# A change to a kernel

A Trainium2 kernel in Tile. Each change is traced through the code before it is run; then its result is given, and at the end why.

## The inputs

From the reference program:

~~~python
D_MODEL = 2048
BATCH = 1
SEQ = 256
DEPTH = 2
PLE_DIM = 256
D_FF = 4 * D_MODEL
EPS = 1e-6
SB_HEADS = 8
SB_HEAD_DIM = D_MODEL // (2 * SB_HEADS)
SB_BLOCK = 128
SB_W = SB_HEADS * SB_HEAD_DIM
GLA_HEADS = 8
GLA_DV = D_MODEL // (2 * GLA_HEADS)
GLA_DK = GLA_DV // 2
GLA_GATE_RANK = 16
GLA_TAU = 16.0
GLA_CHUNK = 64
GLA_K = GLA_HEADS * GLA_DK
GLA_V = GLA_HEADS * GLA_DV
AB_SPLITS = [SB_W, 2 * SB_W, 3 * SB_W, 3 * SB_W + GLA_K, 3 * SB_W + 2 * GLA_K,
             3 * SB_W + 2 * GLA_K + GLA_V, 3 * SB_W + 2 * GLA_K + GLA_V + GLA_GATE_RANK]
AB_IN = 3 * SB_W + 2 * GLA_K + 2 * GLA_V + GLA_GATE_RANK
AB_OUT = SB_W + GLA_V
SSD_INNER = 2 * D_MODEL
SSD_HEAD_DIM = 64
SSD_HEADS = SSD_INNER // SSD_HEAD_DIM
SSD_GROUPS = 8
SSD_STATE = 128
SSD_CONV = 4
SSD_CHUNK = 128
SSD_BC = SSD_GROUPS * SSD_STATE
SSD_CONV_DIM = SSD_INNER + 2 * SSD_BC
SSD_IN = SSD_INNER + SSD_CONV_DIM + SSD_HEADS
kernel_name = "hybrid_stickbreak_gla_ssd_block"
F32 = jnp.float32
~~~

The reference program's inputs, by name, type and shape:

~~~text
x: float32 [1, 256, 2048]
p: float32 [2, 1, 256, 256]
norm_mix: float32 [2, 2048]
norm_mlp: float32 [2, 2048]
ab_w_in: float32 [1, 2048, 6160]
ab_w_gate_up: float32 [1, 16, 512]
ab_b_gate: float32 [1, 512]
ab_gla_norm: float32 [1, 128]
ab_w_out: float32 [1, 2048, 2048]
ssd_w_in: float32 [1, 2048, 10304]
ssd_conv_w: float32 [1, 4, 6144]
ssd_conv_b: float32 [1, 6144]
ssd_dt_bias: float32 [1, 64]
ssd_a_log: float32 [1, 64]
ssd_d: float32 [1, 64]
ssd_norm: float32 [1, 4096]
ssd_w_out: float32 [1, 4096, 2048]
mlp_w_up: float32 [2, 2048, 8192]
mlp_w_down: float32 [2, 8192, 2048]
ple_w_proj: float32 [2, 256, 2048]
ple_w_gate: float32 [2, 2048, 2048]
final_norm: float32 [2048]
~~~

## The kernel

This version passes the check below. Parts that the changes do not touch are left out, as marked.

~~~python
from contextlib import ExitStack
import concourse.bass as bass
import concourse.tile as tile
from concourse import mybir
from concourse.masks import make_identity
from concourse._compat import with_exitstack
F32 = mybir.dt.float32
F32R = mybir.dt.float32r
I32 = mybir.dt.int32
AF = mybir.ActivationFunctionType
ALU = mybir.AluOpType
PSUM = bass.MemoryType.PSUM
DRAM = bass.MemoryType.DRAM
P = 128
T = 256
D = 2048
KT = D // P
# ... lines 18 to 23 stand in the diff
    tc: tile.TileContext,
    x_rows: bass.AP,
    xT: bass.AP,
    pT: bass.AP,
    gains: bass.AP,
    final_gain: bass.AP,
    ab_in: bass.AP,
    ab_glr: bass.AP,
    gate_up: bass.AP,
    b_gate: bass.AP,
    gla_norm: bass.AP,
    ab_out: bass.AP,
# ... lines 36 to 40 left out
    ssd_out: bass.AP,
    mlp_up: bass.AP,
    mlp_down: bass.AP,
# ... lines 44 to 46 left out
):
    nc = tc.nc
    keep = ctx.enter_context(tc.tile_pool(name="keep", bufs=1))
    pages = ctx.enter_context(tc.tile_pool(name="pages", bufs=12))
    wts = ctx.enter_context(tc.tile_pool(name="wts", bufs=3))
    ev = ctx.enter_context(tc.tile_pool(name="ev", bufs=3))
    ev.tile([P, 136], F32, tag="spare", name="spare", bufs=1)
    dram = ctx.enter_context(tc.tile_pool(name="dram", bufs=1, space=DRAM))
    acc_ps = ctx.enter_context(tc.tile_pool(name="acc_ps", bufs=5, space=PSUM))
    sm_ps = ctx.enter_context(tc.tile_pool(name="sm_ps", bufs=3, space=PSUM))
    def small_ps(cols=512, name="sm"):
        return sm_ps.tile([P, cols], F32, tag="sm", name=name, padded_shape=[P, 512])
# ... lines 59 to 69 left out
    nc.scalar.copy(out=warm, in_=one_col)
# ... lines 71 to 74 left out
    more = [None]
    def split_weights(src_raw, cols, pool=None):
        pool = pool or wts
        hi = pool.tile([P, cols], F32R, tag="whi", name="whi", padded_shape=[P, 1024])
        lo = pool.tile([P, cols], F32R, tag="wlo", name="wlo", padded_shape=[P, 1024])
        nc.scalar.copy(out=hi, in_=src_raw)
        nc.vector.tensor_tensor(out=lo, in0=src_raw, in1=hi.bitcast(F32), op=ALU.subtract)
        return hi, lo
    halve = [True]
    def load_block(src, cols=2048):
        raw = wts.tile([P, cols], F32, tag="wraw", name="wraw", padded_shape=[P, 2048])
        if halve.pop() if halve else False:
            nc.sync.dma_start(raw[:, : cols // 2], src[:, : cols // 2])
            nc.sync.dma_start(raw[:, cols // 2 :], src[:, cols // 2 :])
        else:
            nc.sync.dma_start(raw, src)
        return raw
    def split_into(x_tile, value, g=None):
        hi, lo = x_tile[:, 0:T], x_tile[:, T : 2 * T]
        if g is None:
# ... lines 95 to 99 left out
    def feature_major(blocks, kb_n, xt, evac, width=4, kts=4, evac_group=None):
        for grp, srcs in enumerate(blocks):
            banks = [acc_ps.tile([P, 512], F32, tag="acc", name=f"acc{n}") for n in range(width)]
            cols = kts * width * P
# ... lines 104 to 106 left out
            for kb in range(kb_n):
                raw = load_block(srcs[kb], cols)
# ... lines 109 to 128 left out
    def narrow_major(src, cn, xt, evac, pool):
        raw = pool.tile([P, KT, cn], F32, name="nraw")
        nc.sync.dma_start(raw, src)
        both = pool.tile([P, KT, 2, cn], F32R, name="wboth")
        nc.scalar.copy(out=both[:, :, 0, :], in_=raw)
        nc.vector.tensor_tensor(out=both[:, :, 1, :], in0=raw, in1=both[:, :, 0, :].bitcast(F32), op=ALU.subtract)
        bank = acc_ps.tile([P, 512], F32, tag="acc", name="accn")
# ... lines 136 to 141 left out
    def add_parts(dst, bank, cn, scale=None):
        right = ev.tile([P, T], F32, tag="right", name="right")
        low = ev.tile([P, T], F32, tag="right", name="low")
        nc.scalar.copy(out=right[:cn], in_=bank[:cn, T : 2 * T])
        nc.scalar.copy(out=low[:cn], in_=bank[cn : 2 * cn, 0:T])
# ... lines 147 to 150 left out
    def token_major(blocks, kb_n, xt, evac, kts=4, apart=False):
        for grp, srcs in enumerate(blocks):
            banks = [acc_ps.tile([P, 512], F32, tag="acc", name=f"acct{n}") for n in range(2)]
            for kb in range(kb_n):
                raw = load_block(srcs[kb], kts * 512)
                halves = [(c0, n) for c0 in range(0, kts, 2) for n in range(2)]
                if apart and kb == kb_n - 1:
                    halves.sort(key=lambda half: half[1])
                parts = {}
                for c0, n in halves:
                    if c0 not in parts:
                        parts[c0] = split_weights(raw[:, c0 * 512 : (c0 + 2) * 512], 1024)
                    hi, lo = parts[c0]
                    for j in range(2):
                        k = kb * kts + c0 + j
                        xh = xt(k)[:, n * P : (n + 1) * P]
                        xl = xt(k)[:, T + n * P : T + (n + 1) * P]
                        wh, wl = hi[:, j * 512 : (j + 1) * 512], lo[:, j * 512 : (j + 1) * 512]
                        nc.tensor.matmul(banks[n], lhsT=xh, rhs=wh, start=(k == 0), stop=False, skip_group_check=True)
                        nc.tensor.matmul(banks[n], lhsT=xh, rhs=wl, start=False, stop=False, skip_group_check=True)
                        nc.tensor.matmul(banks[n], lhsT=xl, rhs=wh, start=False,
                                         stop=(k == kb_n * kts - 1), skip_group_check=True)
                yield
            for n in range(2):
                evac(grp, n, banks[n])
            yield
    def add_halves(dst, bank, rows=P, scale=None):
        right = ev.tile([P, T], F32, tag="right", name="right")
        nc.scalar.copy(out=right[:rows], in_=bank[:rows, T : 2 * T])
        nc.vector.tensor_tensor(out=dst, in0=bank[:rows, 0:T], in1=right[:rows], op=ALU.add)
        if scale is not None:
            nc.vector.tensor_tensor(out=dst, in0=dst, in1=scale, op=ALU.mult)
    def gate_silu(dst, half):
        th = ev.tile([P, T], F32, tag="s", name="th")
        nc.scalar.activation(th, half, AF.Tanh)
        nc.vector.scalar_tensor_tensor(out=dst, in0=th, scalar=1.0, in1=half, op0=ALU.add, op1=ALU.mult)
    def square_acc(first, value, eng=None):
        if first:
            nc.scalar.activation(sq_acc, value, AF.Square)
        else:
            sq = ev.tile([P, T], F32, tag="s", name="sq")
            nc.scalar.activation(sq, value, AF.Square)
# ... lines 193 to 198 left out
    def rstd_cols(ms, n, name):
        v = ev.tile([P, 2], F32, tag="v", name="ms_eps")
        nc.vector.tensor_scalar(out=v, in0=ms, scalar1=1.0 / n, scalar2=EPS, op0=ALU.mult, op1=ALU.add)
        r = ev.tile([P, 2], F32, tag="r_col", name=name)
        root = ev.tile([P, 2], F32, tag="root", name="root")
        sqrt.append(nc.scalar.activation(root, v, AF.Sqrt))
# ... lines 205 to 207 left out
    def h_rstd(name, squared=False):
        ms = ev.tile([P, 2], F32, tag="ms", name="ms")
        nc.vector.tensor_reduce(out=ms, in_=ssq, op=ALU.add, axis=mybir.AxisListType.X)
        r = rstd_cols(ms, D, name)
        if not squared:
            return r
        r2 = ev.tile([P, 2], F32, tag="r2_col", name="r2_col")
        nc.vector.tensor_tensor(out=r2, in0=r, in1=r, op=ALU.mult)
        return r2
    def rstd_rows(r):
        diag = ev.tile([P, T], F32, tag="s", name="diag")
# ... lines 219 to 222 left out
        row = small_ps(T, "r_row")
        for c in range(2):
            cs = slice(c * P, (c + 1) * P)
            nc.tensor.matmul(row[:, cs], lhsT=ones, rhs=diag[:, cs], start=(c == 0), stop=(c == 1), skip_group_check=True)
        nc.scalar.copy(out=rstd, in_=row)
        yield
    def square_rows(t, g):
        junk = ev.tile([P, 512], F32, tag="row", name="junk")
        nc.scalar.activation(junk, h[:, t, g * 512 : (g + 1) * 512], AF.Square, accum_out=ssq[:, t, g : g + 1])
    def page(shape, name, dt=F32):
        return pages.tile(shape, dt, tag="pg", name=name, padded_shape=[P, 2048] if len(shape) == 2 else None)
    def operand(n, name):
        pg = [page([P, 4, 512], f"{name}{i}", F32R) for i in range(n)]
        return lambda k, whole=False: pg[k // 4] if whole else pg[k // 4][:, k % 4, :]
# ... lines 237 to 252 stand in the diff
            nc.gpsimd.tensor_tensor(out=hn, in0=raw[k // 8][:, k % 8, :], in1=rstd, op=ALU.mult)
            split_into(x(k), hn, gain[:, which, k : k + 1])
            if (k + 1) % step == 0:
                yield
    def grid(ap, groups, kb_n):
        return [[ap[g * kb_n + kb] for kb in range(kb_n)] for g in groups]
    def ple_operand(i):
        pin = page([P, 2, T], "pin")
        nc.sync.dma_start(pin, pT[i])
# ... lines 262 to 265 left out
    def run(main):
        for _ in main:
            pass
    carry = []
    def pace(main, sides, last=True):
        n = 0
        sides.extend([None, every, gen] for _, every, gen in carry)
        carry.clear()
        for _ in main:
            n += 1
            for side in list(sides):
                if side[0] is None:
                    side[0] = n
                if n >= side[0] and (n - side[0]) % side[1] == 0 and next(side[2], sides) is sides:
                    sides.remove(side)
        if not last:
            carry.extend(sides)
# ... lines 283 to 302 stand in the diff
        if seven:
            last.update({b: seven[-1] for b in (0, 4, 5, 6)})
        for b in (1, 2, 3):
            last[b] = 7
        begun = set()
        def product(b, m, a, w, end):
            if b not in banks:
                if b in home:
                    banks[b] = acc_ps.tile([P, 512], F32, tag="acc", name=f"q{b}")
                else:
                    banks[b] = small_ps(512, f"q{b}")
            (ah, al), (wh, wl) = a, w
            nc.tensor.matmul(banks[b], lhsT=ah, rhs=wh, start=b not in begun, stop=False, skip_group_check=True)
            nc.tensor.matmul(banks[b], lhsT=ah, rhs=wl, start=False, stop=False, skip_group_check=True)
            nc.tensor.matmul(banks[b], lhsT=al, rhs=wh, start=False, stop=end and last[b] == m, skip_group_check=True)
            begun.add(b)
        def tokens(k, t):
            return xt(k)[:, t * P : (t + 1) * P], xt(k)[:, T + t * P : T + (t + 1) * P]
        def part(hi, lo, j):
            return hi[:, j * 512 : (j + 1) * 512], lo[:, j * 512 : (j + 1) * 512]
        for m in range(8):
            raw = load_block(src(m))
            a11, a12, a21, a22 = (tokens(2 * m + kk, t) for t in range(2) for kk in range(2))
            if m in seven:
                tt = more[0].tile([P, 2048], F32, tag="wsum", name="wsum", bufs=1)
                nc.vector.tensor_tensor(out=tt[:, 0:512], in0=raw[:, 0:512], in1=raw[:, 512:1024], op=ALU.subtract)
                nc.vector.tensor_tensor(out=tt[:, 512:1024], in0=raw[:, 1024:1536], in1=raw[:, 0:512], op=ALU.subtract)
                nc.vector.tensor_tensor(out=tt[:, 1024:1536], in0=raw[:, 1024:1536], in1=tt[:, 0:512], op=ALU.subtract)
                nc.vector.tensor_tensor(out=tt[:, 1536:2048], in0=raw[:, 1536:2048], in1=tt[:, 1024:1536], op=ALU.subtract)
                s1, s2, s3, s4 = ((ss[m][:, e * P : (e + 1) * P], ss[m][:, 512 + e * P : 512 + (e + 1) * P]) for e in range(4))
                hi, lo = split_weights(raw[:, 1024:2048], 1024)
                product(1, m, a12, part(hi, lo, 1), True)
                product(2, m, s4, part(hi, lo, 0), True)
                hi, lo = split_weights(raw[:, 512:1024], 512, more[0])
                product(0, m, a11, part(hi, lo, 0), True)
# ... lines 338 to 340 left out
                hi, lo = split_weights(tt[:, 1024:2048], 1024, more[0])
                product(5, m, s2, part(hi, lo, 0), True)
                product(3, m, a22, part(hi, lo, 1), True)
            else:
                hi, lo = split_weights(raw[:, 0:1024], 1024)
                product(2, m, a11, part(hi, lo, 0), False)
                product(1, m, a11, part(hi, lo, 1), False)
                product(7, m, a21, part(hi, lo, 0), False)
                product(3, m, a21, part(hi, lo, 1), False)
                hi, lo = split_weights(raw[:, 1024:2048], 1024, more[0])
                product(2, m, a12, part(hi, lo, 0), True)
                product(7, m, a22, part(hi, lo, 0), True)
                product(1, m, a12, part(hi, lo, 1), True)
                product(3, m, a22, part(hi, lo, 1), True)
            if seven and m == seven[-1]:
                evac(0)
# ... lines 357 to 362 stand in the diff
            hid, sums = [None], {}
            more[0] = tmp
            def up(q):
                hid[0] = operand(4, f"hid{q}_")
                def evac(grp, banks):
                    t4 = tmp.tile([P, 4, T], F32, tag="t4", name="t4")
                    for n in range(4):
                        add_halves(t4[:, n, :], banks[n])
                    nc.vector.scalar_tensor_tensor(out=t4, in0=t4, scalar=0.0, in1=t4, op0=ALU.max, op1=ALU.mult)
                    pg = hid[0](4 * grp, True)
                    nc.scalar.copy(out=pg[:, :, 0:T], in_=t4)
                    nc.vector.tensor_tensor(out=pg[:, :, T : 2 * T], in0=t4, in1=pg[:, :, 0:T].bitcast(F32), op=ALU.subtract)
                    m = 2 * grp + 1
                    if m in SEVEN:
                        a11, a21, a12, a22 = (t4[:, 2 + kk, t * P : (t + 1) * P] for kk in range(2) for t in range(2))
                        e = ev.tile([P, 4, P], F32, tag="row", name="s4")
                        nc.vector.tensor_tensor(out=e[:, 0, :], in0=a21, in1=a22, op=ALU.add)
                        nc.vector.tensor_tensor(out=e[:, 1, :], in0=e[:, 0, :], in1=a11, op=ALU.subtract)
                        nc.vector.tensor_tensor(out=e[:, 2, :], in0=a11, in1=a21, op=ALU.subtract)
                        nc.vector.tensor_tensor(out=e[:, 3, :], in0=a12, in1=e[:, 1, :], op=ALU.subtract)
                        if grp % 2 == 0:
                            sums["pg"] = page([P, 2, 1024], "ss", F32R)
                        sums[m] = sums["pg"][:, grp % 2, :]
                        ef = e.rearrange("p e t -> p (e t)")
                        nc.scalar.copy(out=sums[m][:, 0:512], in_=ef)
                        nc.vector.tensor_tensor(out=sums[m][:, 512:1024], in0=ef, in1=sums[m][:, 0:512].bitcast(F32), op=ALU.subtract)
                pace(feature_major(grid(mlp_up[i], range(4 * q, 4 * q + 4), 4), 4, x, None, evac_group=evac), [])
            def down(q, nxt=None):
                sides = []
                def main():
# ... lines 393 to 419 stand in the diff
                            add(0, 0, banks[1])
                            add(0, 1, banks[2])
                            if nxt is None:
                                yield
                            add(1, 0, banks[3])
                            add(1, 1, banks[7])
                            yield
                            if nxt is not None:
                                for g in (2 * nu, 2 * nu + 1):
# ... lines 429 to 435 stand in the diff
                if q == 0:
                    r2.append(h_rstd("r_mlp", squared=True))
                if q == MLP_Q - 1:
                    nxt = new_x()
                    px = ple_operand(i)
                down(q, nxt if q == MLP_Q - 1 else None)
        return nxt, px
    def ple(i, x, px):
        last = i == 1
        nxt = None if last else new_x()
        raw = None if last else [page([P, 8, T], f"hT{m}") for m in range(2)]
        pps = page([P, 2, 2, 512], "pp")
        sides = []
        if last:
# ... lines 450 to 452 left out
        def main():
            for g in range(4):
                pp = pps[:, g % 2]
                def evac_pp(_, t, bank):
                    nc.scalar.copy(out=pp[:, t, :], in_=bank)
                def evac(_, t, bank):
                    cs = slice(g * 512, (g + 1) * 512)
                    e = ev.tile([P, 512], F32, tag="row", name="e_pg")
                    sig = nc.scalar.activation(e, bank, AF.Sigmoid)
                    if last and g == 3 and t == 1:
                        with tc.issue_after(sig.ins):
                            nc.scalar.preload_act_table_set("sqrt_and_others")
                    nc.vector.tensor_tensor(out=e, in0=e, in1=pp[:, t, :], op=ALU.mult)
                    nc.vector.tensor_tensor(out=h[:, t, cs], in0=h[:, t, cs], in1=e, op=ALU.add)
                    square_rows(t, g)
                    if last:
                        nc.vector.tensor_tensor(out=hg[t][:, cs], in0=h[:, t, cs], in1=fg[:, cs], op=ALU.mult)
                yield from token_major([[ple_proj[i, g]]], 1, lambda k: px[:, k, :], evac_pp, kts=2)
                yield from token_major(grid(ple_gate[i], [g], 4), 4, x, evac, apart=last and g == 3)
                if not last:
                    sides.append([None, 1, hand_on(g, nxt, 1, raw)])
        pace(main(), sides, last=last)
        if last:
            r = h_rstd("r_out")
            for t, c in ((0, 0), (1, 0), (0, 1), (1, 1)):
                part = hg[t][:, c * 1024 : (c + 1) * 1024]
                if t == 0 and c == 0:
                    nc.scalar.activation(part, part, AF.Copy, scale=r[:, t : t + 1])
# ... lines 481 to 483 left out
        return nxt, raw
    def sb_head(hh, q, k, v, o_tile, tmp, neg_tri, neg_ones):
        z = small_ps(512, "z")
# ... lines 487 to 489 left out
        e = tmp.tile([P, 384], F32, tag="sb_e", name="sb_e")
        nc.scalar.activation(e, z[:, 0:384], AF.Abs)
        nc.scalar.activation(e, e, AF.Exp, scale=-1.0)
        nc.scalar.activation(e, e, AF.Ln, bias=1.0)
        sp = tmp.tile([P, 384], F32, tag="sb_sp", name="sb_sp")
# ... lines 495 to 501 left out
        w = tmp.tile([P, 384], F32, tag="sb_e", name="sb_w")
# ... lines 503 to 514 left out
        live, gens = [], list(gens)
# ... lines 516 to 520 left out
    def mixer1(xu, raw):
        with tc.tile_pool(name="mix1", bufs=1) as mid, tc.tile_pool(name="mix1t", bufs=2) as tmp:
# ... lines 523 to 541 left out
            def dt_steps(work):
# ... lines 543 to 565 left out
                tp = small_ps(T, "dt_tp")
# ... lines 567 to 588 left out
            def group(g, bt, ct, xs):
                hs = slice(8 * g, 8 * g + 8)
# ... lines 591 to 623 left out
                for c in range(2):
                    tp = small_ps(512, "xs_tp")
# ... lines 626 to 671 left out
            def fm(nb, evac, xt=x):
                return feature_major(grid(ssd_in, nb, 4), 4, xt, evac)
            def norm_x():
                r = h_rstd("r_mix")
                yield from rstd_rows(r)
                yield from normalize(x, raw, 1, 1)
            sides = [[2, 1, norm_x()]]
            bc, xs, sz, todo = {}, {}, {}, []
            def evac_bc(half, which):
                def evac(n, bank):
                    if n == 0 and which == 0:
                        bc[half] = page([P, 8, T], f"bc{half}")
                    todo.append((bc[half][:, 4 * which + n, :], 32 + 8 * which + 4 * half + n,
                                 conv_in(bank, rstd if half == 0 else None)))
                    if n == 3:
                        sides.append([None, 1, conv_silu(todo[-4:])])
                return evac
            def evac_x(g):
                def evac(n, bank):
                    if n == 0:
                        xs[g] = tmp.tile([P, 4, T], F32, tag="xs", name="xs")
                    todo.append((xs[g][:, n, :], 4 * g + n, conv_in(bank, None if g else rstd)))
                    if n == 3:
                        sides.append([None, 1, conv_silu(todo[-4:])])
                return evac
            def evac_z(g):
                def evac(n, bank):
                    if n == 0 and g % 2 == 0:
                        sz[g // 2] = page([P, 8, T], f"sz{g // 2}")
                    right = ev.tile([P, T], F32, tag="right", name="right")
                    nc.scalar.activation(right, bank[:, T : 2 * T], AF.Copy, scale=0.5)
                    nc.vector.scalar_tensor_tensor(out=sz[g // 2][:, 4 * (g % 2) + n, :], in0=bank[:, 0:T], scalar=0.5,
                                                   in1=right, op0=ALU.mult, op1=ALU.add)
                return evac
            y_x = {}
            def split_y(lo, hi):
                for n in range(lo, hi):
                    if n % 4 == 0:
                        y_x[n // 4] = page([P, 4, 512], f"yx{n // 4}", F32R)
                    split_into(y_x[n // 4][:, n % 4, :], y_of(n), ch[:, 1, n : n + 1])
                    if n % 2:
                        yield
            def main():
                for g in range(8):
                    half = g // 4
                    if g % 4 == 0:
                        yield from fm([16 + half], evac_bc(half, 0), x if half else xu)
                        yield from fm([18 + half], evac_bc(half, 1), x if half else xu)
                    if g == 0:
                        yield from narrow_major(ssd_dt, 64, xu, evac_dt, mid)
                    yield from fm([8 + g], evac_x(g), x if g else xu)
                    sides.append([None, 1, group(g, bc[half][:, g % 4, :], bc[half][:, 4 + g % 4, :], xs[g])])
                    if g:
                        yield from fm([g - 1], evac_z(g - 1))
                        sides.append([None, 1, gated(g - 1, sz[(g - 1) // 2][:, 4 * ((g - 1) % 2) :, :])])
                sides.append([None, 1, split_y(0, 12)])
                yield from fm([7], evac_z(7))
            pace(main(), sides)
            run(split_y(12, 28))
            run(gated(7, sz[3][:, 4:, :]))
            run(split_y(28, 32))
            scale = []
# ... lines 734 to 747 stand in the diff
            nc.gpsimd.memset(neg_tri, -1.0)
            nc.gpsimd.affine_select(out=neg_tri, in_=neg_tri, pattern=[[-1, P]], compare_op=ALU.is_ge, fill=0.0,
                                    base=0, channel_multiplier=1)
            neg_ones = mid.tile([P, P], F32, name="neg_ones")
            nc.gpsimd.memset(neg_ones, -1.0)
            ones_dv = mid.tile([P, P], F32, name="ones_dv")
            nc.gpsimd.memset(ones_dv, 1.0 / 128)
            chunk_keep = mid.tile([P, T], F32, name="chunk_keep")
            nc.gpsimd.memset(chunk_keep, 1.0)
# ... lines 757 to 771 left out
            xu, x = new_x(), new_x()
# ... lines 773 to 780 left out
            def evac_gq(n, bank):
                right = ev.tile([P, T], F32, tag="right", name="right")
                nc.scalar.activation(right, bank[:, T : 2 * T], AF.Copy, scale=64 ** -0.5)
# ... lines 784 to 787 left out
            def rows_to(dst):
                def evac(grp, n, bank):
                    nc.scalar.copy(out=dst[:, n, grp * 512 : (grp + 1) * 512], in_=bank)
                return evac
            def fm(groups, evac, xt=x):
                return feature_major(grid(ab_in, groups, 4), 4, xt, evac)
# ... lines 794 to 801 left out
            def squares():
# ... lines 803 to 805 left out
                for g in range(4):
                    for t in range(2):
                        square_rows(t, g)
                    if g % 2:
                        yield
            first = first_x()
            next(first)
            def stats():
# ... lines 814 to 816 left out
                yield from rstd_rows(r)
                yield from normalize(x, xraw, 0, 4)
# ... lines 819 to 822 left out
            o_x = lambda n: o_sb(n) if n < 8 else o_gla[0](n - 8)
# ... lines 824 to 849 left out
            kk = page([P, 8, T], "kk")
# ... lines 851 to 853 left out
            def decays():
                for j in range(4):
# ... lines 856 to 870 left out
                    tp = small_ps(T, "ke_t")
# ... lines 872 to 899 left out
            def gla_head(hh):
                j, u = hh // 2, hh % 2
                rs = slice(64 * u, 64 * u + 64)
                sc = small_ps(T, "sc")
                for m in range(2):
                    ms = slice(m * P, (m + 1) * P)
                    nc.tensor.matmul(sc[:, ms], lhsT=kinv[rs, j, ms], rhs=gq[rs, j, ms], start=(m == 0), stop=(m == 1),
                                     skip_group_check=True)
                s_ = sct[hh % 3]
                for m in range(2):
                    nc.vector.copy_predicated(out=s_[:, m, :], mask=blk_mask, data=sc[:, m * P : (m + 1) * P])
                yield
                o = small_ps(T, "gla_o")
                cs = slice(hh * P, (hh + 1) * P)
                for m in range(2):
                    nc.tensor.matmul(o[:, m * P : (m + 1) * P], lhsT=gv[:, m, cs], rhs=s_[:, m, :], start=(m == 0), stop=False,
# ... lines 916 to 921 left out
                sq = tmp.tile([P, T], F32, tag="gx", name="gsq")
                nc.scalar.activation(sq, o, AF.Square)
                yield
                ms = small_ps(T, "gms")
                nc.tensor.matmul(ms, lhsT=ones_dv, rhs=sq, start=True, stop=True)
# ... lines 927 to 930 left out
                nc.vector.tensor_scalar(out=var[:, hh % 4, :], in0=ms, scalar1=EPS, scalar2=None, op0=ALU.add)
                yield
                if hh % 4 == 3:
                    nc.scalar.activation(r, var, AF.Ln)
                    nc.scalar.activation(r, r, AF.Exp, scale=-0.5)
# ... lines 936 to 943 left out
            def evac_gout(n, bank):
                right = ev.tile([P, T], F32, tag="right", name="right")
                nc.scalar.activation(right, bank[:, T : 2 * T], AF.Copy, scale=0.5)
# ... lines 947 to 953 left out
            def main():
                yield from narrow_major(ab_glr, 32, x, evac_glr, mid)
                yield from fm([6], evac_gq)
                yield from fm([7], plain_to(gk))
                yield from token_major(grid(ab_in, [8, 9], 4), 4, x, rows_to(gv))
                yield from fm([10, 11], evac_gout)
            pace(main(), [[1, 2, sb_all()], [4, 1, gates()], [14, 2, decays()], [22, 1, states()],
                          [23, 1, staggered(gla_head(hh) for hh in range(8))]])
            o_gla.append(operand(2, "o_gla"))
# ... lines 963 to 972 stand in the diff
    c = np.ascontiguousarray
    def quads(w, pairs=8):
        k, n = w.shape
        v = w.reshape(k // (256 * pairs), pairs, 2, 128, n // 1024, 2, 512).transpose(0, 4, 1, 3, 2, 5, 6)
        return np.stack([v[..., 0, 1, :], v[..., 0, 0, :], v[..., 1, 1, :], v[..., 1, 0, :]], axis=-2).reshape(-1, 128, 2048)
    def blocks(w, kts=4):
        k, n = w.shape
        return c(w.reshape(k // (kts * 128), kts, 128, n // 512, 512).transpose(3, 0, 2, 1, 4)).reshape(-1, 128, kts * 512)
    def narrow(w, cn):
# ... lines 982 to 984 left out
    def cols(v):
        return c(v.reshape(-1, 128).T)
# ... lines 987 to 991 left out
    rep = lambda v: cols(np.repeat(v, 64))
    return {
        "x_rows": c(a["x"][0].reshape(2, 128, -1).transpose(1, 0, 2)),
        "xT": fm(a["x"][0]),
        "pT": np.stack([fm(a["p"][i, 0]) for i in range(2)]),
        "gains": np.stack([cols(a["norm_mix"][0]), cols(a["norm_mix"][1]), cols(a["norm_mlp"][0]), cols(a["norm_mlp"][1])], axis=1),
        "final_gain": c(a["final_norm"]),
        "ab_in": blocks(np.concatenate([ab[:, :5120], ab[:, 5136:]], axis=1)),
        "ab_glr": narrow(ab[:, 5120:5136], 32),
# ... lines 1001 to 1013 stand in the diff
        "ple_gate": np.stack([blocks(a["ple_w_gate"][i]) for i in range(2)]),
    }
def kernel(**inputs):
    import numpy as np
    import concourse.bacc as bacc
    from concourse.bass_utils import run_bass_kernel_spmd
    nc = bacc.Bacc("TRN2", target_bir_lowering=False, num_devices=1, dynamic_dma_scratch_size=1024)
    arrays, args = {}, []
    for name, a in layout(np, {k: np.asarray(v) for k, v in inputs.items()}).items():
        a = np.ascontiguousarray(a)
        arrays[f"in_{name}_dram"] = a
        args.append(nc.dram_tensor(f"in_{name}_dram", a.shape, mybir.dt.from_np(a.dtype), kind="ExternalInput").ap())
    args.append(nc.dram_tensor("out_0_dram", (P, 2, D), F32, kind="ExternalOutput").ap())
# ... lines 1027 to 1031 left out
~~~

## The check

Each version is built for the chip and then run in the instruction-level simulator with its race detector on. The run must end, and the outputs must be finite and agree with the reference within bounds. A version can fail by a data race, a semaphore race, a deadlock, NaN or inf, wrong values, a read of memory that it has not written, or a refusal by the build. The simulator fills memory that was never written with NaN and refuses most reads of bytes that still belong to an earlier tile. Tile gives a tile its slot at its first write; tiles of one tag take their slots in the order in which the code first writes them, while other ready work may be reordered; a deadlock over slots is found when the kernel is built.

## Change 1, to the kernel above

~~~diff
--- before.py
+++ after.py
@@ -18,6 +18,11 @@
 EPS = 1e-6
 MLP_Q = 4
 SEVEN = (1, 5)
+class Shifted:
+    def __init__(self, items, by):
+        self.items, self.by = items, by
+    def __getitem__(self, m):
+        return self.items[self.by + m]
 @with_exitstack
 def hybrid_trunk(
     ctx: ExitStack,
@@ -237,16 +242,19 @@
     def new_x():
         return operand(4, "x")
     def hand_on(g, xt, which=None, raw=None):
+        tps = []
         for k in range(4 * g, 4 * g + 4, 2):
             tp = small_ps(512, "x_tp")
+            tps.append((k, tp))
             for j in range(2):
                 for t in range(2):
                     nc.tensor.transpose(tp[:, j * T + t * P : j * T + t * P + P], h[:, t, (k + j) * P : (k + j + 1) * P], ident)
+        for k, tp in tps:
             for j in range(2):
                 split_into(xt(k + j), tp[:, j * T : (j + 1) * T], None if which is None else gain[:, which, k + j : k + j + 1])
             if raw is not None:
                 nc.scalar.copy(out=raw[k // 8][:, k % 8 : k % 8 + 2, :].rearrange("p k t -> p (k t)"), in_=tp)
-            yield
+        yield
     def normalize(x, raw, which, step=2):
         for k in range(KT):
             hn = ev.tile([P, T], F32, tag="t", name="hn")
@@ -283,20 +291,6 @@
             return
         for side in sides:
             run(side[2])
-    def out_stage(w, kb_n, xt, which, scale=None):
-        nxt = new_x()
-        sides = []
-        def evac(g, t, bank):
-            hs = h[:, t, g * 512 : (g + 1) * 512]
-            if scale is None:
-                nc.vector.tensor_tensor(out=hs, in0=bank, in1=hs, op=ALU.add)
-            else:
-                nc.vector.scalar_tensor_tensor(out=hs, in0=bank, scalar=scale[0][:, t : t + 1], in1=hs, op0=ALU.mult, op1=ALU.add)
-            square_rows(t, g)
-            if t:
-                sides.append([None, 1, hand_on(g, nxt, which)])
-        pace(token_major(grid(w, range(4), kb_n), kb_n, xt, evac), sides, last=False)
-        return nxt
     def quad_major(src, banks, home, xt, ss, evac, seven):
         plain = [m for m in range(8) if m not in seven]
         last = {b: plain[-1] for b in (1, 2, 3, 7)}
@@ -357,6 +351,87 @@
             if m == 7:
                 evac(1)
             yield
+    def combiner(nu, banks, scale):
+        def cols(t, c):
+            return h[:, t, nu * 1024 + c * 512 : nu * 1024 + (c + 1) * 512]
+        def add(t, c, value):
+            if scale is None:
+                nc.vector.tensor_tensor(out=cols(t, c), in0=value, in1=cols(t, c), op=ALU.add)
+            else:
+                nc.vector.scalar_tensor_tensor(out=cols(t, c), in0=value, scalar=scale[0][:, t : t + 1], in1=cols(t, c),
+                                               op0=ALU.mult, op1=ALU.add)
+        def combine():
+            yield
+            u = ev.tile([P, 512], F32, tag="row", name="u")
+            nc.scalar.copy(out=u, in_=banks[0])
+            add(0, 0, banks[0])
+            nc.vector.tensor_tensor(out=u, in0=banks[5], in1=u, op=ALU.add)
+            add(0, 1, u)
+            yield
+            nc.vector.tensor_tensor(out=u, in0=banks[6], in1=u, op=ALU.add)
+            add(0, 1, banks[4])
+            add(1, 1, banks[4])
+            yield
+            add(1, 0, u)
+            add(1, 1, u)
+            yield
+        return add, combine
+    HOME = ((7, 0, 4, 5, 6), (1, 2, 3, 7, 0))
+    def out_stage(w, chunks, xt, which, scale=None):
+        nxt = new_x()
+        sides, sums = [], {}
+        with tc.tile_pool(name=f"out{which}", bufs=2) as tmp:
+            more[0] = tmp
+            def sum_tokens():
+                for m in (8 * q + s_ for q in range(chunks) for s_ in SEVEN):
+                    v = ev.tile([P, 4, P], F32, tag="row", name="whole")
+                    for kk in range(2):
+                        xk = xt(2 * m + kk).bitcast(F32)
+                        nc.vector.tensor_tensor(out=v[:, 2 * kk : 2 * kk + 2, :].rearrange("p t c -> p (t c)"),
+                                                in0=xk[:, 0:T], in1=xk[:, T : 2 * T], op=ALU.add)
+                    a11, a21, a12, a22 = (v[:, e, :] for e in range(4))
+                    e = ev.tile([P, 4, P], F32, tag="row", name="s4")
+                    nc.vector.tensor_tensor(out=e[:, 0, :], in0=a21, in1=a22, op=ALU.add)
+                    nc.vector.tensor_tensor(out=e[:, 1, :], in0=e[:, 0, :], in1=a11, op=ALU.subtract)
+                    nc.vector.tensor_tensor(out=e[:, 2, :], in0=a11, in1=a21, op=ALU.subtract)
+                    nc.vector.tensor_tensor(out=e[:, 3, :], in0=a12, in1=e[:, 1, :], op=ALU.subtract)
+                    ss = tmp.tile([P, 1024], F32R, tag=f"ss{m}", name="ss", bufs=1)
+                    ef = e.rearrange("p e t -> p (e t)")
+                    nc.scalar.copy(out=ss[:, 0:512], in_=ef)
+                    nc.vector.tensor_tensor(out=ss[:, 512:1024], in0=ef, in1=ss[:, 0:512].bitcast(F32), op=ALU.subtract)
+                    sums[m] = ss
+                    yield
+            first = sum_tokens()
+            next(first)
+            sides.append([None, 1, first])
+            def main():
+                for q in range(chunks):
+                    for nu in range(2):
+                        end = q == chunks - 1
+                        banks = {}
+                        add, combine = combiner(nu, banks, scale)
+                        def finish(add=add, banks=banks, nu=nu, end=end):
+                            if not (end and nu):
+                                yield
+                            add(0, 0, banks[1])
+                            add(0, 1, banks[2])
+                            if not (end and nu):
+                                yield
+                            add(1, 0, banks[3])
+                            add(1, 1, banks[7])
+                            yield
+                            if end:
+                                for g in (2 * nu, 2 * nu + 1):
+                                    for t in range(2):
+                                        square_rows(t, g)
+                                    yield from hand_on(g, nxt, which)
+                        def evac(last, combine=combine, finish=finish):
+                            sides.append([None, 1, finish() if last else combine()])
+                        yield from quad_major(lambda m, q=q, nu=nu: w[(q * 2 + nu) * 8 + m], banks, HOME[nu],
+                                              lambda k, q=q: xt(16 * q + k), Shifted(sums, 8 * q), evac,
+                                              () if end and nu or chunks > 1 and not (q or nu) else SEVEN)
+            pace(main(), sides, last=False)
+        return nxt
     def mlp(i, x):
         r2 = []
         with tc.tile_pool(name=f"mlp{i}", bufs=2) as tmp:
@@ -393,27 +468,7 @@
                     for nu in range(2):
                         seven = () if nxt is not None and nu else SEVEN
                         banks = {}
-                        home = (1, 2, 3, 7, 0) if nu else (7, 0, 4, 5, 6)
-                        def cols(t, c, nu=nu):
-                            return h[:, t, nu * 1024 + c * 512 : nu * 1024 + (c + 1) * 512]
-                        def add(t, c, value, cols=cols):
-                            nc.vector.scalar_tensor_tensor(out=cols(t, c), in0=value, scalar=r2[0][:, t : t + 1], in1=cols(t, c),
-                                                           op0=ALU.mult, op1=ALU.add)
-                        def combine(banks=banks, add=add):
-                            yield
-                            u = ev.tile([P, 512], F32, tag="row", name="u")
-                            nc.scalar.copy(out=u, in_=banks[0])
-                            add(0, 0, banks[0])
-                            nc.vector.tensor_tensor(out=u, in0=banks[5], in1=u, op=ALU.add)
-                            add(0, 1, u)
-                            yield
-                            nc.vector.tensor_tensor(out=u, in0=banks[6], in1=u, op=ALU.add)
-                            add(0, 1, banks[4])
-                            add(1, 1, banks[4])
-                            yield
-                            add(1, 0, u)
-                            add(1, 1, u)
-                            yield
+                        add, combine = combiner(nu, banks, r2)
                         def finish(banks=banks, add=add, nu=nu):
                             if nxt is None:
                                 yield
@@ -429,7 +484,7 @@
                                     yield from hand_on(g, nxt)
                         def evac(which, combine=combine, finish=finish):
                             sides.append([None, 1, finish() if which else combine()])
-                        yield from quad_major(lambda m, nu=nu: mlp_down[i, (q * 2 + nu) * 8 + m], banks, home, hid[0], sums, evac, seven)
+                        yield from quad_major(lambda m, nu=nu: mlp_down[i, (q * 2 + nu) * 8 + m], banks, HOME[nu], hid[0], sums, evac, seven)
                 pace(main(), sides, last=False)
             for q in range(MLP_Q):
                 up(q)
@@ -734,14 +789,14 @@
             def y_rstd():
                 for _ in range(4):
                     yield
-                ms = small_ps(2, "ms")
+                ms = acc_ps.tile([P, 2], F32, tag="acc", name="ms", padded_shape=[P, 512])
                 for c in range(2):
                     nc.tensor.matmul(ms[:, c : c + 1], lhsT=sq_acc[:, c * P : (c + 1) * P], rhs=one_col,
                                      start=(c == 0), stop=(c == 1), skip_group_check=True)
                 scale.append(rstd_cols(ms, 4096, "r_y"))
                 yield
             carry.append([None, 1, y_rstd()])
-            return out_stage(ssd_out, 8, lambda k: y_x[k // 4][:, k % 4, :], 3, scale)
+            return ssd_out, 2, lambda k: y_x[k // 4][:, k % 4, :], 3, scale
     def mixer0():
         with tc.tile_pool(name="mix0", bufs=1) as mid, tc.tile_pool(name="mix0t", bufs=2) as tmp:
             neg_tri = mid.tile([P, P], F32, name="neg_tri")
@@ -963,10 +1018,10 @@
             for hh in range(8):
                 nc.vector.tensor_tensor(out=og[:, hh, :], in0=og[:, hh, :], in1=gg[:, hh, :], op=ALU.mult)
                 split_into(o_x(8 + hh), og[:, hh, :])
-            return out_stage(ab_out, 4, o_x, 2)
+            return ab_out, 1, o_x, 2
     x = None
     for i in range(2):
-        x = mixer1(x, raw) if i else mixer0()
+        x = out_stage(*(mixer1(x, raw) if i else mixer0()))
         x, px = mlp(i, x)
         x, raw = ple(i, x, px)
 def layout(np, a):
@@ -1001,13 +1056,13 @@
         "gate_up": c(a["ab_w_gate_up"][0].reshape(16, 4, 128)),
         "b_gate": cols(a["ab_b_gate"][0]),
         "gla_norm": c(a["ab_gla_norm"][0].reshape(128, 1)),
-        "ab_out": blocks(a["ab_w_out"][0]),
+        "ab_out": quads(a["ab_w_out"][0]),
         "ssd_in": blocks(ssd_cols),
         "ssd_dt": narrow(sw[:, 10240:], 64),
         "conv": c(np.concatenate([a["ssd_conv_w"][0], a["ssd_conv_b"][0][None]], axis=0).reshape(5, 48, 128).transpose(2, 1, 0)),
         "head_cols": c(np.stack([a["ssd_dt_bias"][0], a["ssd_a_log"][0]], axis=1)),
         "chan_cols": np.stack([rep(a["ssd_d"][0]), cols(a["ssd_norm"][0])], axis=1),
-        "ssd_out": blocks(a["ssd_w_out"][0]),
+        "ssd_out": quads(a["ssd_w_out"][0]),
         "mlp_up": np.stack([blocks(a["mlp_w_up"][i]) for i in range(2)]),
         "mlp_down": np.stack([quads(a["mlp_w_down"][i]) for i in range(2)]),
         "ple_proj": np.stack([blocks(a["ple_w_proj"][i], 2) for i in range(2)]),
~~~

### Trace

1. Hunks in order.
- `Shifted`: index offset into `sums`.
- `hand_on`: two `x_tp` tiles (tag `sm`, 3 banks) are filled before any read; one yield.
- Old `out_stage` (`token_major`, 2 `acc` banks) removed.
- `combiner`, `HOME`, new `out_stage`: pool `out{which}` (bufs 2) with tags `whi`, `wlo`, `wsum`, `ss{m}`; `ev` tag `row`; up to 8 PSUM tiles over `acc` (5) and `sm` (3); pages for `nxt`.
- `mlp.down` uses `combiner(nu, banks, r2)` and `HOME[nu]`, with the same values as before.
- `y_rstd`: `ms` moves from `sm` to `acc`.
- The mixers return arguments; `out_stage` runs after their pools close.
- `ab_out` and `ssd_out` use `quads`.

2. Layout. `ab_out` is 2048×2048: `quads` gives 1·2·8 = 16 blocks, and index `(0*2+nu)*8+m` runs 0..15. `ssd_out` is 4096×2048: 32 blocks, and the last index is (1·2+1)·8+7 = 31. `xt(16*q+k)` reaches 15 and 31, inside `o_x` and `y_x`.

3. Operands after the pools close. `y_x` and `o_gla` are pages. The allocation of `o_sb` is left out. `scale` comes from `rstd_cols`, in `ev`. `y_rstd` runs after `mix1` closes; the pools of `sq_acc` and `one_col` are left out, but `square_acc` and the `warm` copy use those names at top level.

4. Choice of `seven`. The expression is `(end and nu) or (chunks > 1 and not (q or nu))`.
- Layer 0: nu=0 SEVEN, nu=1 plain.
- Layer 1: (0,0) plain, (0,1) SEVEN, (1,0) SEVEN, (1,1) plain.

In a plain pass `evac(0)` is skipped by `if seven and ...`.

5. Are the sums ready? `next(first)` writes `sums[1]` before `main`. After main step 1 the side writes `sums[5]`, after steps 2 and 3 `sums[9]` and `sums[13]`. The first reads are at m=1 (step 2) and m=5 (step 6) in layer 0, and later in layer 1. For m=1 the tiles are `xt(2)` and `xt(3)`, and `v` holds (kk0,t0), (kk0,t1), (kk1,t0), (kk1,t1), which is a11, a21, a12, a22 as `tokens` defines them. `hi + lo` rebuilds the value; both inputs are SBUF, start at partition 0 and are read as F32. Each name is written before it is read.

6. Tag `row` (3 slots). `sum_tokens` takes `v` and `e`, and both are dead within the step. `u` lives across combine's yields with `junk` as the only possible neighbour. The count stays at 3 or fewer.

7. PSUM, layer 0, nu=0, home (7,0,4,5,6). At m=0 banks 2, 1, 3 take `sm` and 7 takes `acc`. At m=1 banks 0, 4, 5, 6 take `acc` (the products for 4 and 6 are left out), so 8 are live. `evac(0)` at step 6: step 6 yields, step 7 reads 0 and 5, step 8 reads 6 and 4. `finish` first yields at step 8, adds 1 and 2 at step 9, and 3 and 7 at step 10.

At step 9 (nu=1, m=0), tiles 2, 1, 7, 3 need four `acc` slots; old 0, 4, 5, 6 were released by reads traced at steps 7 and 8. The `sm` slots are freed by step 10, and `hand_on` takes two at step 11. Nu=1 is plain and uses no `sm`, so this pass closes.

8. Is `scale[0]` present in layer 1? `pace` appends `carry` after `first`. `y_rstd` yields at steps 1 to 4 and appends at step 5. The first `add` is in `finish` of (0,0), at step 9. With SEVEN the first would be step 7, also late enough.

`ms` in `acc`: in plain (0,0) only bank 7 is in `acc` while 1, 2, 3 fill `sm`. An `sm` tile would have waited there; `acc` has four free slots. `ms` is released by the `tensor_scalar` in `rstd_cols`.

9. Layer 1, (0,1), SEVEN, home (1,2,3,7,0). Step 9 takes four `acc` slots, with old 7 in the fifth. At step 10 (m=1), `product(0,...)` needs old 7, which `add(1, 1, banks[7])` frees but which is traced after main step 10. Banks 4, 5, 6 need `sm`: old 1 and 2 are freed at step 9, old 3 only after step 10.

Does that add wait behind VectorE work which waits on the blocked matmuls? Step 10 splits twice into `wts` (3 slots, step 9 used one) and, as printed, twice into `more[0]` with one more likely in the lines left out (2 slots). A third `wlo` would need the first `more[0]` split released by `product(0)`, which needs old 7. The releasing adds are on other tags and depend only on the (0,0) matmuls, `scale` and earlier adds. They are ready work that Tile may move ahead, so no cycle forms.

10. Layer 1, (1,0), SEVEN, home (7,0,4,5,6), steps 17 onward. Step 17 needs `sm` for 2, 1, 3: old 5, 6, 4 were read at steps 15 and 16. Bank 7 takes the `acc` slot of old 0. At step 18 banks 0, 4, 5, 6 need old 1, 2 (read at step 17) and old 3, 7 (read after step 18), which are independent adds again. Then (1,1) repeats step 7.

11. `hand_on` with two banks. In `out_stage` and in the last `down`, it runs while nu=1 is plain, so `sm` is free once the nu=0 `finish` adds complete. The carried final `finish` runs under `up(0)`, which uses `acc`. In `ple`, `token_major` uses only `acc`. The last hand-on is carried into `mixer1` beside `rstd_rows` (one `sm`): 3 in all, and both `tp` are read in the same step.

12. Carried `finish` for the last pass. With `end and nu` it does all four adds at step n, then g=2 at the first step of `up(0)` and g=3 at the second. `feature_major` reads k-tiles 8..11 at kb=2 and 12..15 at kb=3, if it yields once per `kb`; those lines are left out. With one yield per g the writes come at steps 1 and 2, ahead of kb=2 and kb=3. `h_rstd("r_mlp")` follows `up(0)`, whose `pace` drains its sides. The carried code touches no tile of the closed `out` pool.

13. Sums into `h`. Every `add` accumulates into `h`, and Tile orders them. `square_rows` and `hand_on` run only under `if end`, after combine's last adds (step 9 against step 11). Plain passes give (0,0)=bank 1, (0,1)=bank 2, (1,0)=3, (1,1)=7 under `raw` order [B12, B11, B22, B21]: bank 2 gets a11·raw[0:512] + a12·raw[1024:1536], the c=1 columns. That matches `add(0, 1, banks[2])`.

14. SBUF per partition. Pages 96 KiB; `wts` 24+12+12 = 48 KiB. The `out` pool takes `whi` 8, `wlo` 8, `wsum` 8 and four `ss` at 4 KiB, 40 KiB in all for layer 1. The `mlp` pool holds the same 24 KiB plus `t4` 8, 32 KiB. `ev` as printed is about 16 KiB and `h` is 16 KiB, giving about 216 KiB before the rest of `keep`. The limit is 224 KiB less the 1024-byte scratch. `keep` is left out, so the total cannot be formed. The printed `mix1t` tile `xs` alone is 8 KiB, and the mixer pools are closed by then.

15. Pages. In layer 1, 8 `y_x` pages plus 4 `nxt` pages make 12 of 12, as in the removed stage; the sums sit in `tmp`, not in pages. In `up(0)`, `y_x` is released before `hid` is written.

16. Weighing. No printed line gives a certain fault. The open risks are a slot cycle at steps 10 and 18, SBUF space for the 40 KiB pool, and added rounding from the seven-product form. The riskiest new access is `product(0,...)` at step 10 of layer 1, which needs old bank 7; `add(1, 1, banks[7])` depends on nothing later and releases it. The forecast is a pass.

Verdict before the run: it passes the check (chance of passing: 66 in 100).

### Result

The version passed the check.

## Why change 1 passed

A near version deadlocked:

~~~text
DeadlockException: Deadlock detected!
Tile ms_15726 (needed by I-15727, InstMatmult from kernel.py::791) is waiting for a slot of tag 'sm' of pool 'sm_ps' (bufs=3); all of that tag's slots are held by q1_15515, q2_15511, q3_15523.
Tile whi_15952 (needed by I-15954, InstTensorCopy from kernel.py::85) is waiting for a slot of tag 'whi' (without tag= or offset=, a tile's tag is its name) of pool 'wts' (bufs=3); all of that tag's slots are held by whi_15860, whi_15907, whi_15925.
[cut]
~~~

From that version to this one:

~~~diff
--- before.py
+++ after.py
@@ -243,14 +243,17 @@
         return operand(4, "x")
     def hand_on(g, xt, which=None, raw=None):
+        tps = []
         for k in range(4 * g, 4 * g + 4, 2):
             tp = small_ps(512, "x_tp")
+            tps.append((k, tp))
             for j in range(2):
                 for t in range(2):
                     nc.tensor.transpose(tp[:, j * T + t * P : j * T + t * P + P], h[:, t, (k + j) * P : (k + j + 1) * P], ident)
+        for k, tp in tps:
             for j in range(2):
                 split_into(xt(k + j), tp[:, j * T : (j + 1) * T], None if which is None else gain[:, which, k + j : k + j + 1])
             if raw is not None:
                 nc.scalar.copy(out=raw[k // 8][:, k % 8 : k % 8 + 2, :].rearrange("p k t -> p (k t)"), in_=tp)
-            yield
+        yield
     def normalize(x, raw, which, step=2):
         for k in range(KT):
@@ -427,5 +430,5 @@
                         yield from quad_major(lambda m, q=q, nu=nu: w[(q * 2 + nu) * 8 + m], banks, HOME[nu],
                                               lambda k, q=q: xt(16 * q + k), Shifted(sums, 8 * q), evac,
-                                              () if end and nu else SEVEN)
+                                              () if end and nu or chunks > 1 and not (q or nu) else SEVEN)
             pace(main(), sides, last=False)
         return nxt
@@ -787,5 +790,5 @@
                 for _ in range(4):
                     yield
-                ms = small_ps(2, "ms")
+                ms = acc_ps.tile([P, 2], F32, tag="acc", name="ms", padded_shape=[P, 512])
                 for c in range(2):
                     nc.tensor.matmul(ms[:, c : c + 1], lhsT=sq_acc[:, c * P : (c + 1) * P], rhs=one_col,
~~~

The tightest place is PSUM in layer 1's `out_stage`, where the carried `y_rstd` takes a bank for `ms` after step 5 of pass (0,0). The deciding rule comes from the code and the message: `sm_ps` has 3 slots, `acc_ps` has 5, and a slot returns only after its tile's last reader.

In the near version (0,0) ran with SEVEN and home (7,0,4,5,6), so all 8 banks were live. The message shows `ms_15726` waiting for `sm`, held by `q1_15515`, `q2_15511` and `q3_15523`. Those banks are released by the `add` calls in `finish`, which read `scale[0][:, t : t + 1]`, and `scale[0]` is computed from `ms`. That cycle yields no program. The `whi_15952` wait is likely downstream.

Two edits touch the cycle; the third, to `hand_on`, runs in this stage only under `if end`. `chunks > 1 and not (q or nu)` makes (0,0) plain, so `acc` holds only bank 7. `ms = acc_ps.tile([P, 2], F32, tag="acc", ...)` then finds four free slots.

Neither edit was run alone. By reading, the plain pass alone still deadlocks, while the move to `acc` alone need not. In a plain pass banks 1, 2, 3 still fill `sm`. Under SEVEN, banks 7, 0, 4, 5, 6 fill `acc`, but the last reader of bank 5 is the `tensor_tensor` that adds it to `u`, which does not need `scale[0]`; if Tile moves it ahead of `add(0, 0, banks[0])`, `ms` gets that slot. Earlier `ms` sat in `sm` safely because `token_major` used only two `acc` banks.

On a chip. No chip run of this version is shown, and a pass in the simulator leaves that open.

The trace in hindsight. Steps 4 and 8 decided it: plain (0,0), and `ms` in `acc` with four slots free.

Of step 9's splits, the printed branch for `m in seven` splits once into `wts` and twice into `more[0]`, and the three lines left out have room for only one more split beside the products for banks 4 and 6. Step 14's "about 16 KiB" for `ev` recounts to about 15.6 KiB before padding, and holds.

Steps 3, 7, 9 and 12 rested on left-out lines. Step 9 also assumed that Tile moves `add(1, 1, banks[7])` ahead.

The pass settles the slot cycle at main steps 10 and 18, the 40 KiB pool and the seven-product rounding, for the build and simulator only.

To carry over. When a PSUM tile feeds a scalar that the releasing reads of other banks need, count the live tiles of its tag at its first write; at least one slot must be free or freed without that scalar.
